# A change to a kernel

A Trainium2 kernel in Tile for eight cores. Each change is traced through the code before it is run; then its result is given, and at the end why.

## The inputs

From the reference program:

~~~python
D_MODEL = 1024
BATCH = 1
SEQ = 2048
DEPTH = 2
CHUNK = 64
HEAD_DIM = 64
ROPE_THETA = 10000.0
EPS = 1e-6
NEG_INF = -1e30
A_Q_HEADS = 8
A_KV_HEADS = 2
A_WINDOW = 128
A_WIN_CHUNKS = A_WINDOW // CHUNK
B_HEADS = 8
B_PREV_CHUNKS = 8
B_MAX_REL = 128
C_HEADS = 8
C_V_DIM = 2 * HEAD_DIM
Q_BLOCK = 128
A_Q = A_Q_HEADS * HEAD_DIM
A_KV = A_KV_HEADS * HEAD_DIM
A_W = A_Q
B_W = B_HEADS * HEAD_DIM
EVEN_IN = A_Q + 2 * A_KV + A_W + 4 * B_W
EVEN_MIX = A_W + B_W
C_QK = C_HEADS * 2 * HEAD_DIM
C_W = C_HEADS * C_V_DIM
ODD_IN = 2 * C_QK + 2 * C_W
N_EVEN = (DEPTH + 1) // 2
N_ODD = DEPTH // 2
EVEN_SIZES = (A_Q, A_KV, A_KV, A_W, B_W, B_W, B_W, B_W)
kernel_name = "chunk_causal_hybrid_swa_relbias_diffattn"
_drawn_inputs = setup_float32
def setup_float32(seed: int = 0) -> dict:
    key = jax.random.key(0)
    ks = jax.random.split(key, 24)
    f32 = jnp.float32
    def gain(k, shape):
        return jnp.ones(shape, f32) + 0.02 * jax.random.normal(k, shape, f32)
    return {
        "x": jax.random.normal(ks[0], (BATCH, SEQ, D_MODEL), f32),
        "ev_norm": gain(ks[1], (N_EVEN, D_MODEL)),
        "ev_w_in": jax.random.normal(ks[2], (N_EVEN, D_MODEL, EVEN_IN), f32) * D_MODEL ** -0.5,
        "ev_w_out": jax.random.normal(ks[3], (N_EVEN, EVEN_MIX, D_MODEL), f32) * EVEN_MIX ** -0.5,
        "ev_a_q_norm": gain(ks[4], (N_EVEN, HEAD_DIM)),
        "ev_a_k_norm": gain(ks[5], (N_EVEN, HEAD_DIM)),
        "ev_a_sinks": jax.random.normal(ks[6], (N_EVEN, A_Q_HEADS), f32),
        "ev_b_q_norm": gain(ks[7], (N_EVEN, HEAD_DIM)),
        "ev_b_k_norm": gain(ks[8], (N_EVEN, HEAD_DIM)),
        "ev_b_rel_bias": 0.5 * jax.random.normal(ks[9], (N_EVEN, B_HEADS, 2 * B_MAX_REL + 1), f32),
        "od_norm": gain(ks[10], (N_ODD, D_MODEL)),
        "od_w_in": jax.random.normal(ks[11], (N_ODD, D_MODEL, ODD_IN), f32) * D_MODEL ** -0.5,
        "od_w_out": jax.random.normal(ks[12], (N_ODD, C_W, D_MODEL), f32) * C_W ** -0.5,
        "od_q_norm": gain(ks[13], (N_ODD, HEAD_DIM)),
        "od_k_norm": gain(ks[14], (N_ODD, HEAD_DIM)),
        "od_lambda_q1": 0.1 * jax.random.normal(ks[15], (N_ODD, HEAD_DIM), f32),
        "od_lambda_k1": 0.1 * jax.random.normal(ks[16], (N_ODD, HEAD_DIM), f32),
        "od_lambda_q2": 0.1 * jax.random.normal(ks[17], (N_ODD, HEAD_DIM), f32),
        "od_lambda_k2": 0.1 * jax.random.normal(ks[18], (N_ODD, HEAD_DIM), f32),
        "od_subln": gain(ks[19], (N_ODD, C_V_DIM)),
    }
def setup_float32(seed=0):
    import zlib
    import numpy as np
    out = dict(_drawn_inputs(seed))
    spreads = {}
    factors = {'ev_norm': 8.0,
     'ev_a_q_norm': 8.0,
     'ev_a_k_norm': 8.0,
     'ev_a_sinks': 8.0,
     'ev_b_q_norm': 8.0,
     'ev_b_k_norm': 8.0,
     'ev_b_rel_bias': 2.875,
     'od_norm': 3.695,
     'od_q_norm': 7.012,
     'od_k_norm': 7.223,
     'od_lambda_q1': 2.692,
     'od_lambda_k1': 3.707,
     'od_lambda_q2': 2.876,
     'od_lambda_k2': 5.849,
     'od_subln': 8.0}
    for name, (base, spread) in spreads.items():
        noise = np.random.default_rng([zlib.crc32(name.encode()), seed]).standard_normal(out[name].shape)
        drawn = base * np.exp(spread * noise) if base else spread * noise
        out[name] = __import__('jax').numpy.asarray(drawn.astype(out[name].dtype))
    for name, factor in factors.items():
        out[name] = (out[name] * factor).astype(out[name].dtype)
    return out
def setup_inputs():
    return {k: jnp.asarray(v).astype(jnp.bfloat16) for k, v in setup_float32(0).items()}
~~~

## The kernel

This version passes the check below.

~~~python
import math
import numpy as np
import concourse.bass as bass
import concourse.tile as tile
from concourse import mybir
from concourse.masks import make_identity
F32 = mybir.dt.float32
F16 = mybir.dt.float16
BF16 = mybir.dt.bfloat16
ACT = mybir.ActivationFunctionType
ALU = mybir.AluOpType
AX = mybir.AxisListType
S, D, P, NT = 2048, 1024, 128, 16
EPS = 1e-6
BIG = 60000.0
GROUPS = [list(range(8))]
EVEN_OFF = dict(aq=0, ak=512, av=640, ag=768, bq=1280, bk=1792, bv=2304, bg=2816)
def input_shard_spec():
    eight = ("core_a", "core_b", "hbm")
    return {
        "ev_a_sinks": (None, eight),
        "ev_b_rel_bias": (None, eight, None),
    }
def _tables():
    inv = 1.0 / (10000.0 ** (np.arange(0, 64, 2, dtype=np.float32) / np.float32(64)))
    ang = np.arange(S, dtype=np.float32)[:, None] * inv[None, :].astype(np.float32)
    cos, sin = np.cos(ang).astype(np.float32), np.sin(ang).astype(np.float32)
    tok = lambda a: np.ascontiguousarray(a.reshape(NT, P, 32).transpose(1, 0, 2))
    ch = np.arange(S) // 64
    oh16 = (ch[None, :] % 16 == np.arange(16)[:, None]).astype(np.float32)
    oh32 = (ch[None, :] == np.arange(32)[:, None]).astype(np.float32)
    qa = np.zeros((16, S), np.float32)
    qb = np.zeros((32, S), np.float32)
    for t in range(NT):
        for cq in (2 * t, 2 * t + 1):
            cols = slice(cq * 64, cq * 64 + 64)
            okA = {(cq - j) % 16 for j in range(3)}
            okB = {(cq - j) % 16 for j in range(9)}
            for j in range(16):
                qa[j, cols] = 0.0 if j in okA else -BIG
                qb[j, cols] = 0.0 if j in okB else -BIG
            for c in range(2 * t - 8, 2 * t - 2):
                qb[16 + c % 16, cols] = 1.0
    qc = np.where(np.arange(32)[:, None] <= ch[None, :], 0.0, -BIG).astype(np.float32)
    auxA = np.stack([qa, oh16 * BIG], 1)
    auxB = np.stack([qb, np.concatenate([oh16 * BIG, oh16], 0)], 1)
    auxC = np.concatenate([np.stack([qc, oh32 * BIG], 1), np.zeros((32, 2, S), np.float32)], 0)
    return tok(cos), tok(sin), auxA.astype(np.float16), auxB.astype(np.float16), auxC.astype(np.float16)
def kernel(tc, ins, outs):
    nc = tc.nc
    out = outs[0]
    cos_np, sin_np, auxA_np, auxB_np, auxC_np = _tables()
    cos_d = nc.inline_tensor(cos_np, name="cos_tab")
    sin_d = nc.inline_tensor(sin_np, name="sin_tab")
    auxA_d = nc.inline_tensor(auxA_np, name="aux_a")
    auxB_d = nc.inline_tensor(auxB_np, name="aux_b")
    auxC_d = nc.inline_tensor(auxC_np, name="aux_c")
    lam_init = 0.8 - 0.6 * math.exp(-0.3)
    V, A, G, PE = nc.vector, nc.scalar, nc.gpsimd, nc.tensor
    pid = nc.partition_id()
    from contextlib import ExitStack
    with ExitStack() as es:
        es.enter_context(nc.allow_non_contiguous_dma(reason="small gathers"))
        es.enter_context(nc.allow_low_precision(reason="fp16 operands"))
        cst = es.enter_context(tc.tile_pool(name="cst", bufs=1))
        wk = es.enter_context(tc.tile_pool(name="wk", bufs=3))
        sm = es.enter_context(tc.tile_pool(name="sm", bufs=6))
        l1s = ExitStack()
        l1p = l1s.enter_context(tc.tile_pool(name="l1p", bufs=1))
        xo = cst.tile([P, 2, D], BF16, name="xo")
        mhalf = cst.tile([P, 4], F32, name="mhalf")
        V.memset(mhalf[:], -0.5)
        warm = cst.tile([P, 1], F32, name="warm")
        A.activation(warm[:], mhalf[:, 0:1], ACT.Exp)
        g1 = cst.tile([P, D], BF16, name="g1", tag="gd")
        nc.sync.dma_start(out=xo[:, 0, :], in_=ins["x"][0, bass.ds(pid * 128, 128), :])
        A.dma_start(out=g1[:], in_=ins["ev_norm"][0].partition_broadcast(P))
        nc.sync.dma_start(out=xo[:, 1, :], in_=ins["x"][0, bass.ds(pid * 128 + 1024, 128), :])
        def bload(ap1d, n, name, q=G):
            t = cst.tile([P, n], BF16, name=name)
            q.dma_start(out=t[:], in_=ap1d.partition_broadcast(P))
            return t
        gaq = bload(ins["ev_a_q_norm"][0], 64, "gaq")
        gak = bload(ins["ev_a_k_norm"][0], 64, "gak")
        gbq = bload(ins["ev_b_q_norm"][0], 64, "gbq")
        gbk = bload(ins["ev_b_k_norm"][0], 64, "gbk")
        gq2 = bload(ins["od_q_norm"][0], 64, "gq2")
        gk2 = bload(ins["od_k_norm"][0], 64, "gk2")
        cosT = cst.tile([P, NT, 32], F32, name="cosT", tag="yr0")
        sinT = cst.tile([P, NT, 32], F32, name="sinT", tag="yr1")
        nc.sync.dma_start(out=cosT[:], in_=cos_d[:])
        nc.sync.dma_start(out=sinT[:], in_=sin_d[:])
        w1 = cst.tile([P, 8, 512], BF16, name="w1")
        w1v = ins["ev_w_in"][0].rearrange("(k p) n -> p k n", p=P)
        kvh = (pid // 4) * 64
        hq = pid * 64
        secs = [("aq", hq), ("bq", hq), ("ak", kvh), ("bk", hq), ("av", kvh), ("bv", hq), ("ag", hq), ("bg", hq)]
        for j, (nm, off) in enumerate(secs):
            nc.sync.dma_start(out=w1[:, :, j * 64:(j + 1) * 64], in_=w1v[:, :, bass.ds(off + EVEN_OFF[nm], 64)])
        idb = cst.tile([P, P], BF16, name="idb")
        make_identity(nc, idb[:])
        idh = cst.tile([P, P], F16, name="idh")
        V.tensor_copy(idh[:], idb[:])
        Q1 = cst.tile([P, 2, S], F16, name="Q1")
        Q2 = cst.tile([P, 2, S], F16, name="Q2")
        hT = [cst.tile([P, 1024], F16, name=f"hT{h}") for h in range(2)]
        yT = [cst.tile([P, 8, 128], F16, name=f"yT{h}") for h in range(2)]
        x2 = cst.tile([P, 2, D], F32, name="x2")
        def rms_scale(dst, ssq, inv_n, eps, n):
            t = sm.tile([P, n], F32, name="rms_t", tag=f"rms{n}")
            V.tensor_scalar(t[:], ssq, inv_n, eps, ALU.mult, ALU.add)
            G.tensor_tensor(dst, t[:], mhalf[:, 0:n], ALU.pow)
        def a2a(src, dst):
            with tc.collective(replica_groups=GROUPS, shared_outs=[dst[:]], sems=1) as cc:
                (recv,) = cc.sems
                inc = cc.remote_dma_broadcast_einops(dst[:], src[:], remote_sem=recv, rearrange="R p S c -> S p R c")
                cc.wait_inc(recv, inc, acquire=[dst[:]])
        def gather(src, dst):
            with tc.collective(replica_groups=GROUPS, shared_outs=[dst[:]], sems=1) as cc:
                (recv,) = cc.sems
                inc = cc.remote_dma_broadcast_einops(dst[:], src[:], remote_sem=recv, repeat="R p f -> S p R f")
                cc.wait_inc(recv, inc, acquire=[dst[:]])
        pst = ExitStack()
        ps_ = pst.enter_context(tc.tile_pool(name="ps1", bufs=1, space=bass.MemoryType.PSUM))
        class PS:
            def tile(self, shape, dt, name=None, tag=None):
                tag = tag or name
                return ps_.tile(shape, dt, name=name, tag=tag, bufs={"pj": 2, "S": 2}.get(tag, 1))
        ps = PS()
        hn = {}
        def norm(src, gain, h):
            h16 = wk.tile([P, D], F16, name="h16", bufs=1)
            ss = sm.tile([P, 1], F32, name="ss2")
            A.activation(h16[:], src, ACT.Square, accum_out=ss[:])
            rs = sm.tile([P, 1], F32, name="rs2")
            rms_scale(rs[:], ss[:], 1.0 / D, EPS, 1)
            V.scalar_tensor_tensor(h16[:], src, rs[:], gain[:], ALU.mult, ALU.mult)
            hn[h] = h16
        def norm_a(src, h):
            h16 = wk.tile([P, D], F16, name="h16", bufs=1)
            ss = sm.tile([P, 1], F32, name="ss2")
            A.activation(h16[:], src, ACT.Square, accum_out=ss[:])
            rs = sm.tile([P, 1], F32, name="rs2")
            rms_scale(rs[:], ss[:], 1.0 / D, EPS, 1)
            hn[h] = (h16, rs)
        def norm_b(src, gain, h):
            h16, rs = hn[h]
            V.scalar_tensor_tensor(h16[:], src, rs[:], gain[:], ALU.mult, ALU.mult)
            hn[h] = h16
        def spread(h, dst):
            h16 = hn[h]
            th = ps.tile([P, 8, P], F16, name="thp", tag="pt")
            for k in range(8):
                PE.transpose(th[:, k, :], h16[:, k * P:(k + 1) * P], idh[:])
            A.copy(hT[h][:], th[:].rearrange("p k c -> p (k c)"))
            gather(hT[h], dst)
        hA1 = [cst.tile([P, 8, 1024], F16, name=f"hB{h}", tag=f"xh{h}") for h in range(2)]
        for h in range(2):
            norm(xo[:, h, :], g1, h)
            spread(h, hA1[h])
        QKa = l1p.tile([P, 2, S], F16, name="QKa")
        QKb = l1p.tile([P, 2, S], F16, name="QKb")
        V.memset(QKa[64:128], 0.0)
        V.memset(QKb[0:64], 0.0)
        nc.sync.dma_start(out=QKa[64:80], in_=auxA_d[:])
        nc.sync.dma_start(out=QKb[0:32], in_=auxB_d[:])
        rel = ins["ev_b_rel_bias"]
        T = nc.dram_tensor("rel_ext", [1, 384], BF16)
        r1 = rel[0, 0:1, :]
        nc.sync.dma_start(out=T[0:1, 0:256], in_=r1[:, 1:257])
        nc.sync.dma_start(out=T[0, 256:383].unsqueeze(1), in_=r1[0, 256:257].partition_broadcast(127))
        biasn = l1p.tile([P, 256], BF16, name="biasn")
        hk = wk.tile([P, 256], BF16, name="hk", tag="th", bufs=2)
        nc.sync.dma_start(out=hk[:], in_=bass.AP(T[:].tensor, 0, [[1, P], [1, 256]]))
        V.tensor_copy(biasn[:], hk[:, ::-1])
        cfb = cst.tile([P, 1], BF16, name="cfb")
        V.memset(cfb[:], 1.0)
        nc.sync.dma_start(out=cfb[16:32], in_=r1[0, 256:257].partition_broadcast(16))
        V.tensor_scalar(QKb[0:32, 0, :], QKb[0:32, 0, :], cfb[0:32], None, ALU.mult)
        sinkb = cst.tile([P, 1], BF16, name="sinkb")
        nc.sync.dma_start(out=sinkb[:], in_=ins["ev_a_sinks"][0].partition_broadcast(P))
        sink = cst.tile([P, 1], F32, name="sink")
        V.tensor_copy(sink[:], sinkb[:])
        nsk = cst.tile([P, 2], F32, name="nsk")
        V.memset(nsk[:], 3.0e38)
        V.tensor_scalar(nsk[:, 0:1], sinkb[:], -1.0, None, ALU.mult)
        def rope_tables(gq, gk, nm, pool):
            g = cst.tile([P, 2, 64], F32, name="gt" + nm)
            gn = cst.tile([P, 2, 64], F32, name="gn" + nm)
            V.tensor_scalar(g[:, 0, :], gq[:], 0.125, None, ALU.mult)
            V.tensor_copy(g[:, 1, :], gk[:])
            V.tensor_scalar(gn[:, :, 0:32], g[:, :, 32:64], -1.0, None, ALU.mult)
            V.tensor_copy(gn[:, :, 32:64], g[:, :, 0:32])
            c = pool.tile([P, NT, 2, 64], F32, name="C" + nm)
            s = pool.tile([P, NT, 2, 64], F32, name="Sn" + nm)
            for j in range(2):
                for tab, gg, dst in ((cosT, g, c), (sinT, gn, s)):
                    V.tensor_tensor(
                        dst[:, :, j, :].rearrange("p t (h d) -> p t h d", h=2),
                        tab[:].unsqueeze(2).to_broadcast([P, NT, 2, 32]),
                        gg[:, j, :].rearrange("p (h d) -> p h d", h=2).unsqueeze(1).to_broadcast([P, NT, 2, 32]),
                        ALU.mult)
            return c, s
        C1, S1 = rope_tables(gaq, gak, "1", l1p)
        gb = cst.tile([P, 2, 64], F32, name="gb")
        V.tensor_scalar(gb[:, 0, :], gbq[:], 0.125, None, ALU.mult)
        V.tensor_copy(gb[:, 1, :], gbk[:])
        w2 = cst.tile([P, 8, 512], BF16, name="w2")
        w2v = ins["od_w_in"][0].rearrange("(k p) n -> p k n", p=P)
        for j in range(4):
            nc.sync.dma_start(out=w2[:, :, j * 128:(j + 1) * 128], in_=w2v[:, :, bass.ds(pid * 128 + j * 1024, 128)])
        wo1 = cst.tile([P, 8, D], BF16, name="wo1", tag="wo")
        nc.sync.dma_start(out=wo1[0:64], in_=ins["ev_w_out"][0, 0:512, :].rearrange("(r p) n -> p r n", p=64))
        nc.sync.dma_start(out=wo1[64:128], in_=ins["ev_w_out"][0, 512:1024, :].rearrange("(r p) n -> p r n", p=64))
        g2 = cst.tile([P, D], BF16, name="g2", tag="gd")
        nc.sync.dma_start(out=g2[:], in_=ins["od_norm"][0].partition_broadcast(P))
        sub = bload(ins["od_subln"][0], 128, "sub", nc.sync)
        nc.sync.dma_start(out=Q1[64:128], in_=auxC_d[:])
        nc.sync.dma_start(out=Q2[0:64], in_=auxC_d[:])
        subs = cst.tile([P, 128], F32, name="subs")
        V.tensor_scalar(subs[:], sub[:], 0.5 * (1.0 - lam_init), None, ALU.mult)
        lqs = [bload(ins["od_lambda_" + n][0], 64, "l" + n, nc.sync) for n in ("q1", "k1", "q2", "k2")]
        lsum = cst.tile([P, 2], F32, name="lsum")
        ltmp = cst.tile([P, 64], F32, name="ltmp")
        for j in range(2):
            V.tensor_tensor(ltmp[:], lqs[2 * j][:], lqs[2 * j + 1][:], ALU.mult)
            V.tensor_reduce(lsum[:, j:j + 1], ltmp[:], AX.X, ALU.add)
        lexp = cst.tile([P, 2], F32, name="lexp")
        A.activation(lexp[:], lsum[:], ACT.Exp)
        nlam = cst.tile([P, 1], F32, name="nlam")
        V.tensor_tensor(nlam[:], lexp[:, 1:2], lexp[:, 0:1], ALU.subtract)
        V.tensor_scalar(nlam[:], nlam[:], -lam_init, None, ALU.add)
        yr = [cst.tile([P, 8, 128], F16, name=f"yr{h}", tag=f"yr{h}") for h in range(2)]
        V1 = l1p.tile([P, NT, 128], F16, name="V1")
        V2 = cst.tile([P, NT, 128], F16, name="V2")
        SG = cst.tile([P, NT, 128], F16, name="SG")
        hA = [cst.tile([P, 8, 1024], F16, name=f"hA{h}", tag=f"xh{h}") for h in range(2)]
        def qk_norm(pj, eps):
            sq = wk.tile([P, 256], F32, name="sq", bufs=2)
            A.activation(sq[:], pj[:, 0:256], ACT.Square)
            ss = sm.tile([P, 4], F32, name="ss")
            V.tensor_reduce(ss[:], sq[:].rearrange("p (g d) -> p g d", g=4), AX.X, ALU.add)
            rs = sm.tile([P, 4], F32, name="rs")
            rms_scale(rs[:], ss[:], 1.0 / 64, eps, 4)
            qn = wk.tile([P, 4, 64], F32, name="qn", bufs=2)
            V.tensor_tensor(qn[:], pj[:, 0:256].rearrange("p (g d) -> p g d", g=4),
                            rs[:].unsqueeze(2).to_broadcast([P, 4, 64]), ALU.mult)
            return qn
        def put_qk(ps, qk16, dlo, dhi, t):
            tq = ps.tile([P, 2, P], F16, name="tq", tag="x")
            for j in range(2):
                PE.transpose(tq[:, j, :], qk16[:, j * 128:(j + 1) * 128], idh[:])
            c = slice(t * P, (t + 1) * P)
            V.tensor_copy(dlo[0:64, :, c], tq[0:64])
            A.copy(dhi[64:128, :, c], tq[64:128])
        st = {}
        rt2 = []
        dr = {}
        def live(t):
            return 0 <= t < NT
        def project1(t, ks):
            if not live(t):
                return
            if ks[0] == 0:
                st[t] = dict(pj=ps.tile([P, 512], F32, name="pj"))
            pj = st[t]["pj"]
            for k in ks:
                PE.matmul(pj[:], hA1[t // 8][:, t % 8, k * P:(k + 1) * P], w1[:, k, :], start=(k == 0), stop=(k == 7))
        def squares1(t):
            if not live(t):
                return
            d = st[t]
            d["sq"] = wk.tile([P, 256], F32, name="sq", bufs=2)
            A.activation(d["sq"][:], d["pj"][:, 0:256], ACT.Square)
        def gates1(t):
            if not live(t):
                return
            d = st[t]
            A.activation(V1[:, t, :], d["pj"][:, 256:384], ACT.Copy, scale=0.5)
            d["th"] = wk.tile([P, 128], F32, name="th", bufs=2)
            A.activation(d["th"][:], d["pj"][:, 384:512], ACT.Tanh, scale=0.5)
            ss = sm.tile([P, 4], F32, name="ss")
            V.tensor_reduce(ss[:], d["sq"][:].rearrange("p (g d) -> p g d", g=4), AX.X, ALU.add)
            d["rs"] = sm.tile([P, 4], F32, name="rs")
            rms_scale(d["rs"][:], ss[:], 1.0 / 64, EPS, 4)
        def swish1(t):
            if not live(t):
                return
            d = st[t]
            d["sg"] = wk.tile([P, 128], F32, name="sg", bufs=6)
            V.scalar_tensor_tensor(d["sg"][:], d["th"][:], 1.0, d["pj"][:, 384:512], ALU.add, ALU.mult)
        def rotate1(t):
            if not live(t):
                return
            d = st[t]
            qn = wk.tile([P, 4, 64], F32, name="qn", bufs=2)
            V.tensor_tensor(qn[:], d["pj"][:, 0:256].rearrange("p (g d) -> p g d", g=4),
                            d["rs"][:].unsqueeze(2).to_broadcast([P, 4, 64]), ALU.mult)
            qk16 = wk.tile([P, 2, 2, 64], F16, name="qk16")
            q4 = qn[:].rearrange("p (a b) d -> p a b d", a=2)
            G.tensor_tensor(qk16[:, :, 1, :], q4[:, :, 1, :], gb[:], ALU.mult)
            t1 = wk.tile([P, 2, 64], F32, name="t1", bufs=2)
            t2 = wk.tile([P, 2, 64], F32, name="t2", bufs=2)
            G.tensor_tensor(t1[:], q4[:, :, 0, :], C1[:, t], ALU.mult)
            for h in range(2):
                G.tensor_tensor(t2[:, :, h * 32:h * 32 + 32], q4[:, :, 0, 32 - h * 32:64 - h * 32],
                                S1[:, t, :, h * 32:h * 32 + 32], ALU.mult)
            G.tensor_tensor(qk16[:, :, 0, :], t1[:], t2[:], ALU.add)
            d["qk"] = qk16
        def turn1(t):
            if live(t):
                put_qk(ps, st[t]["qk"][:].rearrange("p a b d -> p (a b d)"), QKa, QKb, t)
        def geom1(t):
            n0 = max(0, t - 1)
            nn = (t + 1 - n0) * P
            f0 = max(0, t - 4)
            nf = max(0, (t - 1 - f0)) * P
            return n0, nn, f0, nf, 256 - nn, 512 - nn, 512 + nf
        def score1(t):
            if not live(t):
                return
            n0, nn, f0, nf, a0, b0, b1 = geom1(t)
            Sx = ps.tile([P, 1024], F32, name="Sx", tag="S")
            q = slice(t * P, (t + 1) * P)
            PE.matmul(Sx[:, a0:256], QKa[:, 0, q], QKa[:, 1, n0 * P:(t + 1) * P], start=True, stop=True)
            PE.matmul(Sx[:, b0:512], QKb[:, 0, q], QKb[:, 1, n0 * P:(t + 1) * P], start=True, stop=False)
            PE.matmul(Sx[:, b0:512], idb[:], biasn[:, 256 - nn:256], start=False, stop=True)
            if nf:
                PE.matmul(Sx[:, 512:b1], QKb[:, 0, q], QKb[:, 1, f0 * P:f0 * P + nf], start=True, stop=True)
            st[t]["S"] = Sx
        def peaks1(t):
            if not live(t):
                return
            n0, nn, f0, nf, a0, b0, b1 = geom1(t)
            Sx = st[t]["S"]
            nm = sm.tile([P, 2], F32, name="nm")
            V.tensor_reduce(nm[:, 0:1], Sx[:, a0:256], AX.X, ALU.max, negate=True)
            V.tensor_reduce(nm[:, 1:2], Sx[:, b0:b1], AX.X, ALU.max, negate=True)
            V.tensor_tensor(nm[:], nm[:], nsk[:], ALU.min)
            st[t]["nm"] = nm
        def exps1(t):
            if not live(t):
                return
            n0, nn, f0, nf, a0, b0, b1 = geom1(t)
            d = st[t]
            Sx, nm = d["S"], d["nm"]
            d["p"] = p = wk.tile([P, 1024], F16, name="p1", bufs=2)
            d["l"] = l = sm.tile([P, 2], F32, name="l")
            d["es"] = es = sm.tile([P, 1], F32, name="es")
            A.activation(p[:, a0:256], Sx[:, a0:256], ACT.Exp, bias=nm[:, 0:1], accum_out=l[:, 0:1])
            A.activation(p[:, b0:b1], Sx[:, b0:b1], ACT.Exp, bias=nm[:, 1:2], accum_out=l[:, 1:2])
            A.activation(es[:], sink[:], ACT.Exp, bias=nm[:, 0:1])
        def sums1(t):
            if not live(t):
                return
            d = st[t]
            V.tensor_tensor(d["l"][:, 0:1], d["l"][:, 0:1], d["es"][:], ALU.add)
            d["r"] = sm.tile([P, 2], F32, name="r")
            V.reciprocal(d["r"][:], d["l"][:])
        def flip1(t):
            if not live(t):
                return
            n0, nn, f0, nf, a0, b0, b1 = geom1(t)
            d = st[t]
            cols = [a0 + i * P for i in range(nn // P)] + [b0 + i * P for i in range(nn // P)] + [512 + i * P for i in range(nf // P)]
            d["pt"] = ps.tile([P, 8, P], F16, name="pt")
            for i, c in enumerate(cols):
                PE.transpose(d["pt"][:, i, :], d["p"][:, c:c + P], idh[:])
        def land1(t):
            if not live(t):
                return
            n0, nn, f0, nf, a0, b0, b1 = geom1(t)
            n = 2 * (nn // P) + nf // P
            d = st[t]
            d["pts"] = wk.tile([P, 8, P], F16, name="pts", bufs=2)
            A.copy(d["pts"][:, 0:n, :], d["pt"][:, 0:n, :])
        def mix1(t):
            if not live(t):
                return
            n0, nn, f0, nf, a0, b0, b1 = geom1(t)
            d = st[t]
            kts = [n0 + i for i in range(nn // P)] * 2 + [f0 + i for i in range(nf // P)]
            na, n = nn // P, len(kts)
            o = ps.tile([P, 128], F32, name="o", tag="x")
            for i in range(n):
                lo = 0 if i < na else 64
                PE.matmul(o[:, lo:lo + 64], d["pts"][:, i, :], V1[:, kts[i], lo:lo + 64],
                          start=(i == 0 or i == na), stop=(i == na - 1 or i == n - 1))
            d["y"] = y = wk.tile([P, 128], F16, name="y1")
            for j in range(2):
                c = slice(j * 64, j * 64 + 64)
                V.scalar_tensor_tensor(y[:, c], o[:, c], d["r"][:, j:j + 1], d["sg"][:, c], ALU.mult, ALU.mult)
        def tail1(t):
            if not live(t):
                return
            y = st.pop(t)["y"]
            ty = ps.tile([P, P], F16, name="ty", tag="x")
            PE.transpose(ty[:], y[:], idh[:])
            dr[t] = ty
        def drop1(t):
            if live(t):
                V.tensor_copy(yT[t // 8][:, t % 8, :], dr.pop(t)[:])
        pos = {}
        def out1(h, n, tag):
            pos[h, n] = po = ps.tile([P, 512], F32, name="po", tag=tag)
            c = slice(n * 512, (n + 1) * 512)
            for k in range(8):
                PE.matmul(po[:], yr[h][:, k, :], wo1[:, k, c], start=(k == 0), stop=(k == 7))
        def add1(h, n):
            c = slice(n * 512, (n + 1) * 512)
            V.tensor_tensor(x2[:, h, c], pos.pop((h, n))[:], xo[:, h, c], ALU.add)
        def project2(t, ks):
            if not live(t):
                return
            if ks[0] == 0:
                st[t] = dict(pj=ps.tile([P, 512], F32, name="pj", tag=("pj", "S")[t % 2]))
            pj = st[t]["pj"]
            for k in ks:
                PE.matmul(pj[:], hA[t // 8][:, t % 8, k * P:(k + 1) * P], w2[:, k, :], start=(k == 0), stop=(k == 7))
        def gates2(t):
            if not live(t):
                return
            d = st[t]
            A.copy(V2[:, t, :], d["pj"][:, 256:384])
            d["th"] = wk.tile([P, 128], F32, name="th", bufs=2)
            A.activation(d["th"][:], d["pj"][:, 384:512], ACT.Tanh, scale=0.5)
            ss = sm.tile([P, 4], F32, name="ss")
            V.tensor_reduce(ss[:], d["sq"][:].rearrange("p (g d) -> p g d", g=4), AX.X, ALU.add)
            d["rs"] = sm.tile([P, 4], F32, name="rs")
            rms_scale(d["rs"][:], ss[:], 1.0 / 64, EPS, 4)
            sg = wk.tile([P, 128], F32, name="sg", bufs=6)
            V.scalar_tensor_tensor(sg[:], d["th"][:], 1.0, d["pj"][:, 384:512], ALU.add, ALU.mult)
            V.tensor_tensor(SG[:, t, :], sg[:], subs[:], ALU.mult)
        def rotate2(t):
            if not live(t):
                return
            C2, S2 = rt2
            d = st[t]
            qn = wk.tile([P, 4, 64], F32, name="qn", bufs=2)
            V.tensor_tensor(qn[:], d["pj"][:, 0:256].rearrange("p (g d) -> p g d", g=4),
                            d["rs"][:].unsqueeze(2).to_broadcast([P, 4, 64]), ALU.mult)
            q4 = qn[:].rearrange("p (a b) d -> p a b d", a=2)
            t1 = wk.tile([P, 2, 2, 64], F32, name="u1", tag="t1", bufs=2)
            t2 = wk.tile([P, 2, 2, 64], F32, name="u2", tag="t2", bufs=2)
            bc = lambda a, n: a.unsqueeze(2).to_broadcast([P, 2, 2, n])
            for hh, E in ((0, G), (1, V)):
                E.tensor_tensor(t2[:, :, :, hh * 32:hh * 32 + 32], q4[:, :, :, 32 - hh * 32:64 - hh * 32],
                                bc(S2[:, t, :, hh * 32:hh * 32 + 32], 32), ALU.mult)
            V.tensor_tensor(t1[:], q4, bc(C2[:, t], 64), ALU.mult)
            qk16 = wk.tile([P, 256], F16, name="qk16b", tag="qk16")
            G.tensor_tensor(qk16[:], t1[:].rearrange("p a b d -> p (a b d)"), t2[:].rearrange("p a b d -> p (a b d)"), ALU.add)
            d["qk"] = qk16
        def turn2(t):
            if live(t):
                put_qk(ps, st.pop(t)["qk"][:], Q1, Q2, t)
        def step1(s):
            land1(s - 5)
            gates1(s - 1)
            project1(s, (0, 1, 2))
            drop1(s - 6)
            sums1(s - 5)
            turn1(s - 2)
            swish1(s - 1)
            if s == 15:
                add1(0, 0)
                add1(0, 1)
            exps1(s - 4)
            if s == 15:
                norm_a(x2[:, 0, :], 0)
            project1(s, (3, 4))
            score1(s - 3)
            rotate1(s - 1)
            if s == 16:
                norm_b(x2[:, 0, :], g2, 0)
                spread(0, hA[0])
            if s == 13:
                a2a(yT[0], yr[0])
            mix1(s - 5)
            peaks1(s - 3)
            project1(s, (5, 6, 7))
            squares1(s)
            flip1(s - 4)
            tail1(s - 5)
            if s == 14:
                out1(0, 0, "S")
                out1(0, 1, "pt")
        rt2.extend(rope_tables(gq2, gk2, "2", cst))
        with tc.manual_schedule(engines={mybir.EngineType.PE, mybir.EngineType.Activation, mybir.EngineType.DVE, mybir.EngineType.Pool}):
            def step2(s_):
                gates2(s_ - 1)
                project2(s_, (0, 1, 2, 3))
                rotate2(s_ - 1)
                project2(s_, (4, 5, 6, 7))
                if live(s_):
                    squares1(s_)
                turn2(s_ - 2)
            LAP = 2
            for s_ in range(NT + 6):
                step1(s_)
                if s_ >= NT + 6 - LAP:
                    step2(s_ - (NT + 6 - LAP))
            a2a(yT[1], yr[1])
            for s_ in range(LAP, NT + 2):
                step2(s_)
                if s_ == LAP:
                    out1(1, 0, "S")
                    out1(1, 1, "pt")
                    add1(1, 0)
                    add1(1, 1)
                    norm_a(x2[:, 1, :], 1)
                    norm_b(x2[:, 1, :], g2, 1)
                if s_ == LAP + 1:
                    spread(1, hA[1])
        l1s.close()
        wo2 = cst.tile([P, 8, D], BF16, name="wo2", tag="wo")
        nc.sync.dma_start(out=wo2[:], in_=ins["od_w_out"][0].rearrange("(r p) n -> p r n", p=P))
        l2p = es.enter_context(tc.tile_pool(name="l2p", bufs=1, reuse_waits="tile"))
        wc = es.enter_context(tc.tile_pool(name="wc", bufs=2, reuse_waits="tile"))
        yT2 = [l2p.tile([P, 8, 128], F16, name=f"zT{h}") for h in range(2)]
        yr2 = [l2p.tile([P, 8, 128], F16, name=f"zr{h}") for h in range(2)]
        fin = [l2p.tile([P, D], BF16, name=f"fin{h}") for h in range(2)]
        pst.close()
        ps2_ = es.enter_context(tc.tile_pool(name="ps2", bufs=1, space=bass.MemoryType.PSUM, reuse_waits="tile"))
        class PS2:
            def tile(self, shape, dt, name=None, tag=None):
                tag = tag or name
                return ps2_.tile(shape, dt, name=name, tag=tag, bufs=2)
        ps = PS2()
        s2 = {}
        flip_eng = [0]
        def unit_list(i):
            n = i + 1
            chunks = [(c, min(n, c + 8)) for c in range(0, n, 8)]
            return [(i, ci, m, k0, k1) for ci, (k0, k1) in enumerate(chunks) for m in range(2)]
        def scores2(u):
            i, ci, m, k0, k1 = u
            if i not in s2:
                s2[i] = dict(nm=sm.tile([P, 2, 2], F32, name="nm2"), l=sm.tile([P, 2, 2], F32, name="l2"), pm={})
            d = s2[i]
            Q = (Q1, Q2)[m]
            w = (k1 - k0) * P
            q = slice(i * P, (i + 1) * P)
            d["S", ci, m] = Sx = ps.tile([P, 1024], F32, name="Sx", tag="S")
            for c0 in range(0, w, 512):
                c1 = min(w, c0 + 512)
                PE.matmul(Sx[:, c0:c1], Q[:, 0, q], Q[:, 1, k0 * P + c0:k0 * P + c1], start=True, stop=True)
        def peaks2(u):
            i, ci, m, k0, k1 = u
            d = s2[i]
            w = (k1 - k0) * P
            V.tensor_reduce(d["nm"][:, m, ci:ci + 1], d["S", ci, m][:, 0:w], AX.X, ALU.max, negate=True)
        def exps2(u):
            i, ci, m, k0, k1 = u
            d = s2[i]
            w = (k1 - k0) * P
            d["pm"][ci, m] = pm = wc.tile([P, 1024], F16, name="pm", bufs=13)
            A.activation(pm[:, 0:w], d.pop(("S", ci, m))[:, 0:w], ACT.Exp, bias=d["nm"][:, m, ci:ci + 1],
                         accum_out=d["l"][:, m, ci:ci + 1])
        def alphas2(i):
            d = s2[i]
            nm = d["nm"]
            if i >= 8:
                mn = sm.tile([P, 2], F32, name="mn")
                V.tensor_tensor(mn[:], nm[:, :, 0], nm[:, :, 1], ALU.min)
                d["al"] = al = sm.tile([P, 2, 2], F32, name="al")
                for m in range(2):
                    A.activation(al[:, m, :], nm[:, m, :], ACT.Exp, scale=-1.0, bias=mn[:, m:m + 1])
        def stats2(i):
            d = s2[i]
            l = d["l"]
            nch = 1 + i // 8
            d["r"] = r = sm.tile([P, 2], F32, name="r2")
            lt = l[:, :, 0]
            d1s = [idh]
            if nch == 2:
                al = d["al"]
                la = sm.tile([P, 2, 2], F32, name="la")
                G.tensor_tensor(la[:], l[:], al[:], ALU.mult)
                ltt = sm.tile([P, 2], F32, name="ltt")
                G.tensor_tensor(ltt[:], la[:, :, 0], la[:, :, 1], ALU.add)
                lt = ltt[:]
                d1s = [wc.tile([P, P], F16, name=f"d1{ci}") for ci in range(2)]
                for ci in range(2):
                    G.tensor_scalar(d1s[ci][:], idh[:], al[:, 0, ci:ci + 1], None, ALU.mult)
            V.reciprocal(r[:], lt)
            be = sm.tile([P, 1], F32, name="be")
            V.scalar_tensor_tensor(be[:], lt[:, 0:1], nlam[:], r[:, 1:2], ALU.mult, ALU.mult)
            d["dg"] = dg = []
            for ci in range(nch):
                d2 = wc.tile([P, P], F16, name=f"d2{ci}")
                if nch == 1:
                    V.tensor_scalar(d2[:], idh[:], be[:], None, ALU.mult)
                else:
                    V.tensor_scalar(d2[:], idh[:], d["al"][:, 1, ci:ci + 1], be[:], ALU.mult, ALU.mult)
                dg.append((d1s[ci], d2))
        def turn_group(i, g0):
            d = s2[i]
            n = i + 1
            g1_ = min(n, g0 + 4)
            at = ps.tile([P, 4, P], F32, name="at")
            ci = g0 // 8
            d1, d2 = d["dg"][ci]
            for k in range(g0, g1_):
                c = slice((k - 8 * ci) * P, (k - 8 * ci + 1) * P)
                PE.matmul(at[:, k - g0, :], d["pm"][ci, 0][:, c], d1[:], start=True, stop=False)
                PE.matmul(at[:, k - g0, :], d["pm"][ci, 1][:, c], d2[:], start=False, stop=True)
            d["at", g0] = at
        def land_group(i, g0):
            d = s2[i]
            w = min(i + 1, g0 + 4) - g0
            ats = wc.tile([P, 4, P], F16, name="ats", bufs=3)
            flip_eng[0] += 1
            eng = V.tensor_copy if flip_eng[0] % 5 == 0 else A.copy
            eng(ats[:, 0:w], d.pop(("at", g0))[:, 0:w])
            d["ats", g0] = ats
        def mix_group(i, g0):
            d = s2[i]
            n = i + 1
            if g0 == 0:
                d["ob"] = ps.tile([P, 256], F32, name="o")
                d["o"] = d["ob"][:, 0:128]
            o, ats = d["o"], d.pop(("ats", g0))
            for k in range(g0, min(n, g0 + 4)):
                PE.matmul(o, ats[:, k - g0, :], V2[:, k, :], start=(k == 0), stop=(k == n - 1))
        def scale2(i):
                d = s2[i]
                r, o = d["r"], d["o"]
                jk = wc.tile([P, 128], F16, name="jk", bufs=1)
                ss = sm.tile([P, 1], F32, name="sso")
                A.activation(jk[:], o, ACT.Square, scale=r[:, 0:1], accum_out=ss[:])
                t = sm.tile([P, 1], F32, name="rst")
                G.tensor_scalar(t[:], ss[:], 1.0 / 128, EPS, ALU.mult, ALU.add)
                rs = sm.tile([P, 1], F32, name="rso")
                G.tensor_tensor(rs[:], t[:], mhalf[:, 0:1], ALU.pow)
                f = sm.tile([P, 1], F32, name="f")
                G.tensor_tensor(f[:], rs[:], r[:, 0:1], ALU.mult)
                d["f"] = f
        def shape2(i):
            d = s2[i]
            d["y"] = y = wc.tile([P, 128], F16, name="y2")
            V.scalar_tensor_tensor(y[:], d["o"], d["f"][:], SG[:, i, :], ALU.mult, ALU.mult)
        def tail2(i):
            d = s2[i]
            d["ty"] = d["ob"][:, 128:192].bitcast(F16)
            PE.transpose(d["ty"], d["y"][:], idh[:])
        def drop2(i):
            V.tensor_copy(yT2[i // 8][:, i % 8, :], s2.pop(i)["ty"])
        fa = [cst.tile([P, 2, 8, 512], BF16, name=f"fa{h}", tag=f"xh{h}") for h in range(2)]
        def out2(h, n):
            po = ps.tile([P, 512], F32, name="po2", tag="at")
            c = slice(n * 512, (n + 1) * 512)
            for k in range(8):
                PE.matmul(po[:], yr2[h][:, k, :], wo2[:, k, c], start=(k == 0), stop=(k == 7))
            V.tensor_tensor(fin[h][:, c], po[:], x2[:, h, c], ALU.add)
        def deliver(h, n):
            c = slice(n * 512, (n + 1) * 512)
            gather(fin[h][:, c], fa[h][:, n])
            ov = out[0, h * 1024:(h + 1) * 1024, c].rearrange("(r p) d -> p r d", p=P)
            nc.sync.dma_start(out=ov, in_=fa[h][:, n])
        order = list(range(8)) + list(range(15, 7, -1))
        units = [u for i in order for u in unit_list(i)]
        NU = len(units)
        plan = {}
        def at_tick(j, kind, f, *a):
            plan.setdefault((j, kind), []).append((f, a))
        def fire(j, kind):
            for f, a in plan.pop((j, kind), []):
                f(*a)
        def arrive(j, i):
            drop2(i)
            if i == 7:
                a2a(yT2[0], yr2[0])
                at_tick(j + 5, "pe", out2, 0, 0)
                at_tick(j + 7, "pe", out2, 0, 1)
                at_tick(j + 9, "pe", deliver, 0, 0)
                at_tick(j + 10, "pe", deliver, 0, 1)
            if i == order[-1]:
                a2a(yT2[1], yr2[1])
                for n in range(2):
                    out2(1, n)
                    deliver(1, n)
        with tc.manual_schedule(engines={mybir.EngineType.PE, mybir.EngineType.Activation, mybir.EngineType.DVE, mybir.EngineType.Pool}):
            groups, pend, done = [], None, None
            scores2(units[0])
            peaks2(units[0])
            j = 0
            while j < NU or groups or pend or plan:
                fire(j, "act")
                if j + 1 < NU:
                    scores2(units[j + 1])
                last = j < NU and (j + 1 == NU or units[j + 1][0] != units[j][0])
                if j < NU:
                    exps2(units[j])
                if last:
                    alphas2(units[j][0])
                if done is not None and done < 8:
                    fire(j, "dve")
                    stats2(done)
                if j + 1 < NU:
                    peaks2(units[j + 1])
                fire(j, "dve")
                if done is not None and done >= 8:
                    stats2(done)
                done = units[j][0] if last else None
                g = None
                if groups and groups[0][0] <= j:
                    g = groups.pop(0)[1:]
                    turn_group(*g)
                    land_group(*g)
                if pend:
                    mix_group(*pend)
                    i = pend[0]
                    if pend[1] + 4 > i:
                        at_tick(j + 1, "act", scale2, i)
                        at_tick(j + 2, "dve", shape2, i)
                        big = int(i >= 8)
                        at_tick(j + 2 + big, "pe", tail2, i)
                        at_tick(j + 3 + big, "dve", arrive, j + 3 + big, i)
                fire(j, "pe")
                pend = g
                if last:
                    groups.extend((j + 2 + units[j][0] // 8, units[j][0], g0) for g0 in range(0, units[j][0] + 1, 4))
                j += 1
~~~

## The check

Each version is built for the chip and then run in the instruction-level simulator with its race detector on. The run must end, and the outputs must be finite and agree with the reference within bounds. A version can fail by a data race, a semaphore race, a deadlock, NaN or inf, wrong values, a read of memory that it has not written, or a refusal by the build. The simulator fills memory that was never written with NaN and refuses most reads of bytes that still belong to an earlier tile. Tile gives a tile its slot at its first write; tiles of one tag take their slots in the order in which the code first writes them, while other ready work may be reordered; a deadlock over slots is found when the kernel is built. The race detector takes semaphore waits and drains, with what follows from them, as order. Queue order serves between TensorE's matmuls and transposes, except in the row-tile case below; on another engine it does not order a compute instruction's write after an earlier compute instruction's read, whatever the distance. It also counts as data races, when nothing orders them, two engines on one PSUM bank and 32-partition quadrant, reads included; two matmuls from different row tiles of one tiling mode into one bank and quadrant; and two Pool instructions in which different Q7 cores both read or both write the same 16 partitions, the cores being counted from each operand's start partition. A wait on an engine's compute instruction covers its earlier compute instructions. Most reads of SBUF or PSUM bytes last written under another tensor's name are refused, padding included.

## Change 1, to the kernel above

~~~diff
--- before.py
+++ after.py
@@ -120,8 +120,7 @@
                 (recv,) = cc.sems
                 inc = cc.remote_dma_broadcast_einops(dst[:], src[:], remote_sem=recv, repeat="R p f -> S p R f")
                 cc.wait_inc(recv, inc, acquire=[dst[:]])
-        pst = ExitStack()
-        ps_ = pst.enter_context(tc.tile_pool(name="ps1", bufs=1, space=bass.MemoryType.PSUM))
+        ps_ = es.enter_context(tc.tile_pool(name="ps1", bufs=1, space=bass.MemoryType.PSUM))
         class PS:
             def tile(self, shape, dt, name=None, tag=None):
                 tag = tag or name
@@ -413,7 +412,7 @@
             if not live(t):
                 return
             if ks[0] == 0:
-                st[t] = dict(pj=ps.tile([P, 512], F32, name="pj", tag=("pj", "S")[t % 2]))
+                st[t] = dict(pj=ps.tile([P, 512], F32, name="pj", tag=("pj", "pj", "pt")[t % 3]))
             pj = st[t]["pj"]
             for k in ks:
                 PE.matmul(pj[:], hA[t // 8][:, t % 8, k * P:(k + 1) * P], w2[:, k, :], start=(k == 0), stop=(k == 7))
@@ -424,13 +423,19 @@
             A.copy(V2[:, t, :], d["pj"][:, 256:384])
             d["th"] = wk.tile([P, 128], F32, name="th", bufs=2)
             A.activation(d["th"][:], d["pj"][:, 384:512], ACT.Tanh, scale=0.5)
+            sg = wk.tile([P, 128], F32, name="sg", bufs=6)
+            V.scalar_tensor_tensor(sg[:], d["th"][:], 1.0, d["pj"][:, 384:512], ALU.add, ALU.mult)
+            V.tensor_tensor(SG[:, t, :], sg[:], subs[:], ALU.mult)
+        def powers2(t):
+            if not live(t):
+                return
+            d = st[t]
+            d["sq"] = wk.tile([P, 256], F32, name="sq", bufs=2)
+            A.activation(d["sq"][:], d["pj"][:, 0:256], ACT.Square)
             ss = sm.tile([P, 4], F32, name="ss")
             V.tensor_reduce(ss[:], d["sq"][:].rearrange("p (g d) -> p g d", g=4), AX.X, ALU.add)
             d["rs"] = sm.tile([P, 4], F32, name="rs")
             rms_scale(d["rs"][:], ss[:], 1.0 / 64, EPS, 4)
-            sg = wk.tile([P, 128], F32, name="sg", bufs=6)
-            V.scalar_tensor_tensor(sg[:], d["th"][:], 1.0, d["pj"][:, 384:512], ALU.add, ALU.mult)
-            V.tensor_tensor(SG[:, t, :], sg[:], subs[:], ALU.mult)
         def rotate2(t):
             if not live(t):
                 return
@@ -487,24 +492,22 @@
         rt2.extend(rope_tables(gq2, gk2, "2", cst))
         with tc.manual_schedule(engines={mybir.EngineType.PE, mybir.EngineType.Activation, mybir.EngineType.DVE, mybir.EngineType.Pool}):
             def step2(s_):
-                gates2(s_ - 1)
-                project2(s_, (0, 1, 2, 3))
+                project2(s_, (0, 1, 2, 3, 4, 5, 6, 7))
+                powers2(s_)
                 rotate2(s_ - 1)
-                project2(s_, (4, 5, 6, 7))
-                if live(s_):
-                    squares1(s_)
                 turn2(s_ - 2)
+                gates2(s_)
             LAP = 2
             for s_ in range(NT + 6):
                 step1(s_)
                 if s_ >= NT + 6 - LAP:
                     step2(s_ - (NT + 6 - LAP))
             a2a(yT[1], yr[1])
-            for s_ in range(LAP, NT + 2):
+            for s_ in range(LAP, NT):
                 step2(s_)
                 if s_ == LAP:
                     out1(1, 0, "S")
-                    out1(1, 1, "pt")
+                    out1(1, 1, "S")
                     add1(1, 0)
                     add1(1, 1)
                     norm_a(x2[:, 1, :], 1)
@@ -519,13 +522,6 @@
         yT2 = [l2p.tile([P, 8, 128], F16, name=f"zT{h}") for h in range(2)]
         yr2 = [l2p.tile([P, 8, 128], F16, name=f"zr{h}") for h in range(2)]
         fin = [l2p.tile([P, D], BF16, name=f"fin{h}") for h in range(2)]
-        pst.close()
-        ps2_ = es.enter_context(tc.tile_pool(name="ps2", bufs=1, space=bass.MemoryType.PSUM, reuse_waits="tile"))
-        class PS2:
-            def tile(self, shape, dt, name=None, tag=None):
-                tag = tag or name
-                return ps2_.tile(shape, dt, name=name, tag=tag, bufs=2)
-        ps = PS2()
         s2 = {}
         flip_eng = [0]
         def unit_list(i):
@@ -584,20 +580,21 @@
                     G.tensor_scalar(d1s[ci][:], idh[:], al[:, 0, ci:ci + 1], None, ALU.mult)
             V.reciprocal(r[:], lt)
             be = sm.tile([P, 1], F32, name="be")
-            V.scalar_tensor_tensor(be[:], lt[:, 0:1], nlam[:], r[:, 1:2], ALU.mult, ALU.mult)
+            G.tensor_tensor(be[:], lt[:, 0:1], r[:, 1:2], ALU.mult)
+            G.tensor_tensor(be[:], be[:], nlam[:], ALU.mult)
             d["dg"] = dg = []
             for ci in range(nch):
                 d2 = wc.tile([P, P], F16, name=f"d2{ci}")
                 if nch == 1:
-                    V.tensor_scalar(d2[:], idh[:], be[:], None, ALU.mult)
+                    G.tensor_scalar(d2[:], idh[:], be[:], None, ALU.mult)
                 else:
-                    V.tensor_scalar(d2[:], idh[:], d["al"][:, 1, ci:ci + 1], be[:], ALU.mult, ALU.mult)
+                    G.tensor_scalar(d2[:], idh[:], d["al"][:, 1, ci:ci + 1], be[:], ALU.mult, ALU.mult)
                 dg.append((d1s[ci], d2))
         def turn_group(i, g0):
             d = s2[i]
             n = i + 1
             g1_ = min(n, g0 + 4)
-            at = ps.tile([P, 4, P], F32, name="at")
+            at = ps.tile([P, 4, P], F32, name="at", tag="pj")
             ci = g0 // 8
             d1, d2 = d["dg"][ci]
             for k in range(g0, g1_):
@@ -610,14 +607,14 @@
             w = min(i + 1, g0 + 4) - g0
             ats = wc.tile([P, 4, P], F16, name="ats", bufs=3)
             flip_eng[0] += 1
-            eng = V.tensor_copy if flip_eng[0] % 5 == 0 else A.copy
+            eng = V.tensor_copy if flip_eng[0] % 5 in (0, 2) else A.copy
             eng(ats[:, 0:w], d.pop(("at", g0))[:, 0:w])
             d["ats", g0] = ats
         def mix_group(i, g0):
             d = s2[i]
             n = i + 1
             if g0 == 0:
-                d["ob"] = ps.tile([P, 256], F32, name="o")
+                d["ob"] = ps.tile([P, 256], F32, name="o", tag=("x", "pt")[i % 2])
                 d["o"] = d["ob"][:, 0:128]
             o, ats = d["o"], d.pop(("ats", g0))
             for k in range(g0, min(n, g0 + 4)):
@@ -647,7 +644,7 @@
             V.tensor_copy(yT2[i // 8][:, i % 8, :], s2.pop(i)["ty"])
         fa = [cst.tile([P, 2, 8, 512], BF16, name=f"fa{h}", tag=f"xh{h}") for h in range(2)]
         def out2(h, n):
-            po = ps.tile([P, 512], F32, name="po2", tag="at")
+            po = ps.tile([P, 512], F32, name="po2", tag="pj")
             c = slice(n * 512, (n + 1) * 512)
             for k in range(8):
                 PE.matmul(po[:], yr2[h][:, k, :], wo2[:, k, c], start=(k == 0), stop=(k == 7))
@@ -681,10 +678,13 @@
                     deliver(1, n)
         with tc.manual_schedule(engines={mybir.EngineType.PE, mybir.EngineType.Activation, mybir.EngineType.DVE, mybir.EngineType.Pool}):
             groups, pend, done = [], None, None
+            step2(NT)
             scores2(units[0])
             peaks2(units[0])
             j = 0
             while j < NU or groups or pend or plan:
+                if j == 1:
+                    step2(NT + 1)
                 fire(j, "act")
                 if j + 1 < NU:
                     scores2(units[j + 1])
@@ -693,13 +693,10 @@
                     exps2(units[j])
                 if last:
                     alphas2(units[j][0])
-                if done is not None and done < 8:
-                    fire(j, "dve")
-                    stats2(done)
                 if j + 1 < NU:
                     peaks2(units[j + 1])
                 fire(j, "dve")
-                if done is not None and done >= 8:
+                if done is not None:
                     stats2(done)
                 done = units[j][0] if last else None
                 g = None
@@ -719,5 +716,5 @@
                 fire(j, "pe")
                 pend = g
                 if last:
-                    groups.extend((j + 2 + units[j][0] // 8, units[j][0], g0) for g0 in range(0, units[j][0] + 1, 4))
+                    groups.extend((j + 3, units[j][0], g0) for g0 in range(0, units[j][0] + 1, 4))
                 j += 1
~~~

### Trace

1. Hunks in order.
- `ps1` is entered on `es` and no longer closed early.
- `project2` takes tags `("pj","pj","pt")[t % 3]`.
- `gates2` is split: `powers2` now holds the square, the sums and `rs`.
- `step2` is reordered, with `gates2(s_)` last.
- The second loop ends at `NT`, and `out1(1, 1)` moves to tag `S`.
- Pool `ps2` goes, and `ps` stays `PS()`.
- `stats2` moves `be` and `d2` to Pool.
- `at` and `po2` use tag `pj`; `o` uses `("x","pt")[i % 2]`.
- Copies with counter mod 5 equal to 2 go to VectorE.
- `step2(NT)` and `step2(NT + 1)` move into the second schedule.
- `stats2` always follows `fire(j, "dve")`, and groups become ready at `j + 3`.

2. PSUM space. `pj` has two slots of 512 fp32, which is 2 banks. `S` has two of 1024 fp32, which is 4 banks. `pt` is `[P, 8, P]` F16, 2048 bytes, 1 bank. `x` has one slot, 1 bank. The sum is 8 banks, and the Trainium skill's PSUM page gives 8 of 2 KiB. `o` is 1024 bytes and `po2` and `at` are 2048 each, so no tag grows.

3. Does `project2` on `pt` wait for something later? At s=19 `flip1(15)` writes `pt`; `land1(15)` reads it at s=20. `project2(0)` and `project2(1)` take the two `pj` slots at s=20 and 21. `project2(2)` takes `pt` in `step2(2)`, after that land. Its last reader is `rotate2(2)` in `step2(3)`, and `spread(1, hA[1])` writes `thp` on `pt` only after `step2(3)`. `A.copy(hT[h][:], ...)` frees it before `project2(5)`. `project2(8)` needs tile 5 released, and `rotate2(5)` is in `step2(6)`. For `pj`, tile 3 takes tile 0's slot (`rotate2(0)` ran in step 1), tile 4 takes tile 1's (`rotate2(1)` in step 2), tile 15 takes tile 12's (`rotate2(12)` in step 13). Every release is written earlier.

4. Is a value used before its new writer? `rotate2(t)` reads `d["rs"]`, set by `powers2(t)` one step before. `gates2(t)` uses `d["pj"]` in the step that computes it, and `st.pop(t)` comes two steps later in `turn2(t)`. The loop to `NT` covers `gates2(15)` and `powers2(15)`. `step2(16)` does `rotate2(15)` and `turn2(14)`; `step2(17)` does `turn2(15)`; the other calls stop at `live`. All sixteen columns of `Q1`, `Q2`, `V2` and `SG` are written.

5. Do those late steps touch closed memory? `l1s.close()` releases `l1p` only. `rotate2(15)` uses `wk`, `sm`, `ps1`, and `C2`, `S2`, which `rope_tables(gq2, gk2, "2", cst)` puts in `cst`. The new `tq` of `turn2(15)` at j=1 goes on `x`, after `tq(14)` was copied out in `step2(16)`. Columns of tile 15 are first read by the units of i=15; `order` puts those at j=16 to 19, their first `scores2` call at j=15, after j=1. That closes it.

6. `out1(1, 0, "S")` and `out1(1, 1, "S")` take both `S` slots. The last layer-1 `Sx`, tile 15 at s=18, is read by `exps1(15)` at s=19. `add1` frees both before `scores2(units[0])`. In the loop `scores2(units[j + 1])` needs the slot of unit j-1, read by `exps2` at tick j-1 and by `peaks2` earlier still.

7. Can `ob`, now one slot per parity, deadlock? It cannot where the first `mix_group` of i is written after `arrive` of the previous i of that parity. Tiles 0 to 7 have two units each, last at j=1, 3, ... 15; 15 down to 8 have four, last at 19, 23, ... 47.
- i=0: turn 4, mix 5, arrive 8; i=2 first mixes at 9.
- i=1: mix 7, arrive 10; i=3 mixes at 11.
- i=2 arrives at 12; i=4 mixes at 13 and 14, arrives at 17.
- i=3 arrives at 14; i=5 mixes at 15, arrives at 19.
- i=6 first mixes at 17, the tick at which i=4 arrives. `fire(j, "dve")` stands before `mix_group(*pend)`, and `tail2(4)` was at 16.
- i=7 first mixes at 19, with i=5's arrival again earlier in that tick.
- i=7 arrives at 23; i=15 first mixes at 23, again after the `dve` fire. It mixes to 26 and arrives at 30.
- i=14 mixes 27 to 30 on `x` (i=6 arrived at 21), arrives 34; i=13 mixes from 31; i=12 from 35.
- i=13 arrives 38, i=11 mixes 39; i=12 arrives 42, i=10 mixes 43; i=11 arrives 45, i=9 mixes 47; i=10 arrives 49, i=8 mixes 51.

The tight cases all land after the release, so no cycle forms.

8. `pj` in layer 2: `turn_group` and `land_group` share a tick, and `out2` adds its tile out in its own call, at j=28 and 30 for h=0. No `pj` tile outlives its tick there. Tile 15's projection was freed by `rotate2(15)`.

9. The later group start lengthens lives of `pm` and `d2` for i<8. `pm` has 13 slots and one unit per tick: unit 14 (i=7) is last read at tick 19 and needed again at 27; unit 31 (i=12) at 37 and 44. `d20` has two slots: i=4 turns at 12 and 13, and `stats2(6)` writes at 14; i=5 turns at 14 and 15, `stats2(7)` at 16; i=6 ends at 17, `stats2(15)` at 20. Each reader is written first.

10. Pool operands: `lt`, `r`, `nlam`, `be`, `al`, `idh` and `d2` are all SBUF, so the rule that GpSimd cannot touch PSUM is kept. The pointer scalars are fp32. The in-place `be` multiply reads what the preceding Pool instruction wrote; all operands start at partition 0, so each Q7 core meets its own sixteen partitions, and Tile tracks the dependence. The product lt0·r1·nlam equals the earlier lt0·nlam·r1 up to rounding. `stats2(i)` at last+1 precedes the turn at last+3 and `scale2`.

11. Shared banks: in `ob`, `tail2` writes columns 128:192 after `shape2`'s result `y`, which itself needs `scale2`'s `f`. Any clearing of written-bits by that transpose comes after `stop=(k == n - 1)`, so no open sum is lost. `drop2` reads only the transpose's bytes. The additional VectorE land reads `at[:, 0:w]`, exactly what the matmuls wrote. Different live tiles occupy different banks.

12. Weighing: no fault was found. The riskiest new access is the single-slot `ob` at ticks 17, 19 and 23, closed by `fire(j, "dve")` standing ahead of `mix_group(*pend)`. What remains is builder behaviour around tiles held across the two manual schedules. The forecast is that the version passes.

Verdict before the run: it passes the check (chance of passing: 88 in 100).

### Result

The version passed the check.

## Why change 1 passed

A near version deadlocked:

~~~text
concourse.bass_interp.DeadlockException: Deadlock detected!
Tile o_2612 (needed by I-2613, InstMatmult from kernel.py::621) is waiting for a slot of tag 'x' of pool 'ps1' (bufs=1); all of that tag's slots are held by o_2499.
If the tiles on a line above must be live at the same time, raise bufs= for their tag or give some of them another tag.
Core 0, ins I-2614, InstMatmult from kernel.py::621 deadlocked waiting for instruction I-2613, InstMatmult from kernel.py::621 to start in instruction I-2614
Core 0, ins I-2615, InstMatmult from kernel.py::621 deadlocked waiting for instruction I-2614, InstMatmult from kernel.py::621 to start in instruction I-2615
[cut]
~~~

From that version to this one:

~~~diff
--- before.py
+++ after.py
@@ -711,5 +711,5 @@
                         at_tick(j + 1, "act", scale2, i)
                         at_tick(j + 2, "dve", shape2, i)
-                        big = 1
+                        big = int(i >= 8)
                         at_tick(j + 2 + big, "pe", tail2, i)
                         at_tick(j + 3 + big, "dve", arrive, j + 3 + big, i)
~~~

The tightest place is the accumulator `ob`, now one slot per parity: `tag=("x", "pt")[i % 2]` in a pool where both tags have one slot. The rule comes from the code and the message: on a tag with one slot, neither the last reader of the old tile nor anything it needs may be written behind the next tile's first write on that write's engine, where that engine is kept in written order.

Tile 4 has its last unit at tick 9, so `j + 3` puts its groups at 12 and 13 and its mixes at 13 and 14. Tile 6 first mixes at 17. With `big = int(i >= 8)`, `tail2(4)` is at 16 and `arrive` at 17, where `fire(j, "dve")` stands before `mix_group(*pend)`. So `drop2(4)` is written first and the slot is free.

With `big = 1`, `tail2(4)` moves to 17, in `fire(j, "pe")` after the mix, and `drop2(4)` to 18. The mix of tile 6 then waits for a slot whose release, `drop2(4)`, needs `tail2(4)`, and that is written behind the mix on TensorE, an engine kept in written order. The message fits: `o_2612` waits on tag `x`, held by `o_2499`. These are likely tiles 6 and 4, the first even pair whose counts fail; the odd pairs use `pt`. Tiles 0 and 2 at tick 9, and tiles 2 and 4 at tick 13, would still meet in the right order.

The trace in hindsight. The forecast was right. Step 7 decided it: "i=6 first mixes at 17, the tick at which i=4 arrives", with the `dve` fire ahead of the mix. Recounting gives the same ticks, including the other two tight meetings, 19 for tiles 5 and 7 and 23 for tiles 7 and 15. It never names `big`, on which those counts rest, but uses its value correctly.

The result settles step 12's doubt about "tiles held across the two manual schedules": the build accepted them. It also settles the slot handovers of steps 3, 6, 8 and 9 for this program. A simulator pass settles nothing about timing on the chip.

To carry over. When a hand-ordered pipeline gives an accumulator one slot per parity, compute for every pair on a slot the tick of the last reader and of the next first write. Where the ticks are equal, check which call is written first within the tick.
